# A change to a kernel

A Trainium2 kernel in raw Bass. Each change is traced through the code before it is run; then its result is given, and at the end why.

## The inputs

From the reference program:

~~~python
D_MODEL = 1024
BATCH = 1
SEQ = 512
DEPTH = 2
DEC_BATCH = 8
DEC_SEQ = 16
PAST_LEN = 256
CHUNK = 64
Q_BLOCK = 128
N_A = DEPTH // 2
N_B = DEPTH - N_A
SB_HEADS = 16
SB_HEAD_DIM = D_MODEL // SB_HEADS
SB_WIDTH = SB_HEADS * SB_HEAD_DIM
DA_HEADS = 8
DA_HEAD_DIM = D_MODEL // (2 * DA_HEADS)
DA_V_DIM = 2 * DA_HEAD_DIM
DA_WIDTH = DA_HEADS * DA_V_DIM
DA_QK_WIDTH = DA_HEADS * 2 * DA_HEAD_DIM
ROT_DIM = DA_HEAD_DIM // 4
ROPE_THETA = 500000.0
NORM_EPS = 1e-6
MASK_VALUE = -1e30
kernel_name = "yoco_stickbreak_diffattn_stream_step"
_drawn_inputs = setup_inputs
def setup_inputs(seed: int = 0) -> dict:
    key = jax.random.key(seed)
    ks = jax.random.split(key, 32)
    f32 = jnp.float32
    D = D_MODEL
    sd = D ** -0.5
    def nrm(k, shape, s=1.0):
        return jax.random.normal(k, shape, f32) * s
    def gain(k, shape):
        return 1.0 + 0.05 * jax.random.normal(k, shape, f32)
    return {
        "x_prompt": nrm(ks[0], (BATCH, SEQ, D)),
        "x_sample": nrm(ks[1], (DEC_BATCH, DEC_SEQ, D)),
        "c_prompt": nrm(ks[2], (BATCH, D)),
        "c_sample": nrm(ks[3], (DEC_BATCH, D)),
        "cache_a_k": nrm(ks[4], (N_A, DEC_BATCH, PAST_LEN, SB_HEADS, SB_HEAD_DIM)),
        "cache_a_v": nrm(ks[5], (N_A, DEC_BATCH, PAST_LEN, SB_HEADS, SB_HEAD_DIM)),
        "cache_b_k": nrm(ks[6], (DEC_BATCH, PAST_LEN, DA_HEADS, 2, DA_HEAD_DIM)),
        "cache_b_v": nrm(ks[7], (DEC_BATCH, PAST_LEN, DA_HEADS, DA_V_DIM)),
        "ln_pre_a": gain(ks[8], (N_A, D)),
        "ln_post_a": gain(ks[9], (N_A, D)),
        "mod_w_a": nrm(ks[10], (N_A, D, 3 * D), sd),
        "mod_b_a": nrm(ks[11], (N_A, 3 * D), 0.02),
        "w_in_a": nrm(ks[12], (N_A, D, 4 * SB_WIDTH), sd),
        "w_out_a": nrm(ks[13], (N_A, SB_WIDTH, D), SB_WIDTH ** -0.5),
        "ln_kv": gain(ks[14], (D,)),
        "mod_w_kv": nrm(ks[15], (D, 2 * D), sd),
        "mod_b_kv": nrm(ks[16], (2 * D,), 0.02),
        "w_kv_b": nrm(ks[17], (D, DA_QK_WIDTH + DA_WIDTH), sd),
        "ln_pre_b": gain(ks[18], (N_B, D)),
        "ln_post_b": gain(ks[19], (N_B, D)),
        "mod_w_b": nrm(ks[20], (N_B, D, 3 * D), sd),
        "mod_b_b": nrm(ks[21], (N_B, 3 * D), 0.02),
        "w_in_b": nrm(ks[22], (N_B, D, DA_QK_WIDTH + DA_WIDTH), sd),
        "w_out_b": nrm(ks[23], (N_B, DA_WIDTH, D), DA_WIDTH ** -0.5),
        "lambda_q1": nrm(ks[24], (N_B, DA_HEAD_DIM), 0.1),
        "lambda_k1": nrm(ks[25], (N_B, DA_HEAD_DIM), 0.1),
        "lambda_q2": nrm(ks[26], (N_B, DA_HEAD_DIM), 0.1),
        "lambda_k2": nrm(ks[27], (N_B, DA_HEAD_DIM), 0.1),
        "subln_b": gain(ks[28], (N_B, DA_V_DIM)),
    }
def setup_inputs(seed=0):
    import zlib
    import numpy as np
    out = dict(_drawn_inputs(seed))
    spreads = {}
    factors = {'mod_b_kv': 2.701, 'lambda_q1': 5.746, 'lambda_k1': 8.0}
    for name, (base, spread) in spreads.items():
        noise = np.random.default_rng([zlib.crc32(name.encode()), seed]).standard_normal(out[name].shape)
        drawn = base * np.exp(spread * noise) if base else spread * noise
        out[name] = __import__('jax').numpy.asarray(drawn.astype(out[name].dtype))
    for name, factor in factors.items():
        out[name] = (out[name] * factor).astype(out[name].dtype)
    return out
~~~

## The kernel

This version passes the check below. Parts that the changes do not touch are left out, as marked.

~~~python
import math
from contextlib import ExitStack
import numpy as np
import concourse.bass as bass
from concourse import mybir
from concourse.alu_op_type import AluOpType as ALU
F32 = mybir.dt.float32
BF16 = mybir.dt.bfloat16
F32R = mybir.dt.float32r
ACT = mybir.ActivationFunctionType
AX = mybir.AxisListType
P = 128
D = 1024
KT = D // P
SEQ = 512
NT = SEQ // P
NSEQ = 8
NEW = 16
TT = NT + 1
TOK = TT * P
PAST = 256
PK = PAST // P
KEYS = PAST + NEW
PAIRS = 8
HD = 64
NC = 512
ROWS = 1 + NSEQ
SCALE = HD ** -0.5
# ... lines 29 to 32 left out
LAMBDA_INIT = 0.8 - 0.6 * math.exp(-0.3)
# ... lines 34 to 36 left out
C_ID, C_SEL, C_EXP, C_EXS, C_COS, C_SIN, C_M0, C_M1 = 0, 128, 137, 265, 393, 433, 473, 474
# ... lines 38 to 50 left out
        pos = (P * i + p) if i < NT else PAST + p % NEW
# ... lines 52 to 65 left out
def build(nc, i, o):
    ctx = ExitStack()
    with ctx:
        def sb(name, shape, dt=F32):
            return ctx.enter_context(nc.sbuf_tensor(name, shape, dt))
        def sem(name):
            return ctx.enter_context(nc.semaphore(name))
        arena = sb("arena", [P, 141 * KB])
# ... lines 74 to 78 left out
        X, RA, RB, RC, RD, KN = (region(20) for _ in range(6))
        WR, RH = region(16), region(5)
# ... lines 81 to 86 left out
        def cut(r, a, /, **dims):
            names = " ".join(dims)
            return sub(r, a, math.prod(dims.values())).rearrange(f"p ({names}) -> p {names}", **dims)
        hhl = sb("h_parts", [P, 2, KT, TOK], F32R)
        whl = sb("w_parts", [P, 2, 2, 2 * NC], F32R)
# ... lines 92 to 103 stand in the diff
        lnT = sb("lnT", [P, 3, KT])
        biasT = sb("biasT", [P, 6, KT])
        ss = sb("ss", [P, 2 * TT])
        rstd = sb("rstd", [P, 2 * TT])
        small = sb("small", [P, 64])
        ysq = sb("ysq", [P, 2, TT])
        yvar = sb("yvar", [P, 3, TT])
        neglam = sb("neglam", [P, 1])
        sgn = sb("sgn", [P, 1])
        osum = sb("osum", [P, TT * PAIRS])
        subs = sb("subs", [P, 1])
# ... lines 115 to 120 stand in the diff
        xh, h32a = tok(KN), feat(RB)
        kT, qT, gT, v, knat, qnat = feat(RA), feat(RB), feat(RC), tok(RD), tok(KN), tok(RC)
        xh2, hkv32, hb32 = tok(RC), feat(RD), feat(RB)
# ... lines 124 to 147 left out
        ps = [ctx.enter_context(nc.psum_tensor(f"bank{b}", [P, NC], F32)) for b in range(8)]
# ... lines 149 to 171 left out
        def piece(w, c, s):
            return w.rearrange("(k p) n -> p k n", p=P)[:, 2 * s:2 * s + 2, NC * c:NC * (c + 1)]
# ... lines 174 to 179 left out
        SL = 4
        A0, YA, B0, YB = 0, 6, 8, 14
        dst_of = {"ak": knat, "av": v, "aq": qnat, "bk": kbn, "bv": vb, "bq": qbn}
        freed, count = {}, {"act": 0, "dve": 0}
        for ci, (kind, _, _) in enumerate(chunks):
# ... lines 185 to 190 left out
        mods = [("a", i["mod_w_a"][0], c) for c in range(6)] + [("kv", i["mod_w_kv"], c) for c in range(4)] \
            + [("b", i["mod_w_b"][0], c) for c in range(6)]
        order = [0, 2, 1, 3, 4, 5, 14, 15, 6, 7, 8, 9, 10, 11, 12, 13]
        tasks, task_end = [], []
        for pos, m in enumerate(order):
            tasks += [(pos, r) for r in range(1 if mods[m][2] < 4 else 2)]
            task_end.append(len(tasks))
# ... lines 198 to 209 stand in the diff
        s_w, s_mw = [sem(f"weights_in{b}") for b in range(2)], [sem(f"mod_weights_in{b}") for b in range(2)]
        s_whi, s_wlo, s_wu = sem("w_high"), sem("w_low"), sem("w_slot_used")
# ... lines 212 to 219 stand in the diff
        s_hhi, s_hlo, s_hhs, s_hls = sem("h_high"), sem("h_low"), sem("h_high_samples"), sem("h_low_samples")
        s_stored = {n: sem("stored_" + n) for n in ("ak", "av", "bk", "bv")}
        s_rot = sem("rotated")
        s_yv, s_ysr, s_yr, s_ys, s_x2, s_x2p, s_xr, s_xs = (sem(n) for n in (
            "y_variance", "y_sqrt", "y_rstd", "y_scaled", "x_updated_dve", "x_updated_pool", "x_back", "x_spilled"))
        s_gact, s_gate = sem("gate_silu"), sem("gated")
# ... lines 226 to 250 left out
        def wait_read(eng, ci, t):
            for e, v_ in freed[ci, t]:
                eng.wait_ge({"act": s_pjA, "dve": s_pjV}[e], v_)
        def wait_chunk_read(eng, ci):
            for t in (TT - 2, TT - 1):
                wait_read(eng, ci, t)
# ... lines 257 to 263 stand in the diff
                  ("og", ALL[2:] + ALL[:2], (5, 6, 7))]
        tr_of, uses = {}, []
# ... lines 266 to 274 stand in the diff
            return sum(e in u for u, _ in uses[:n + 1])
        def wait_tr_read(eng, n):
            for e in uses[n][0]:
                eng.wait_ge({"act": s_trA, "dve": s_trV}[e], tr_done(n, e))
        def wait_group_read(eng, st, grp):
            wait_tr_read(eng, next(n for n, g in tr_of[st] if g == grp))
        def wait_stage_read(eng, st):
            n = tr_of[st][-1][0]
            for e, s_ in (("act", s_trA), ("dve", s_trV)):
                if tr_done(n, e):
                    eng.wait_ge(s_, tr_done(n, e))
        def tr_dst(dst, grp):
            kind, k = grp
# ... lines 288 to 297 stand in the diff
            beside.setdefault((YB, k), []).append(("og", idx))
        for idx in range(len(ALL)):
            beside.setdefault((A0 + 2, idx + 1) if idx < 7 else (A0 + 3, idx - 6), []).append(("ka", idx))
            beside.setdefault((YB - 2, idx // 2), []).append(("kb", idx))
        for idx in range(len(HALVES[0])):
            beside.setdefault((YA - 1, idx + 1), []).append(("q1a", idx))
            beside.setdefault((YB - 1, idx + 3), []).append(("q1b", idx))
# ... lines 305 to 314 stand in the diff
                wait_slot_used(eng, SL * 11 + k // 2)
            else:
# ... lines 317 to 325 stand in the diff
            return [g for k in (2 * (n % SL), 2 * (n % SL) + 1) for g in beside.get((n // SL, k), []) if g[0] in tr_out]
        block = ctx.enter_context(nc.Block())
        @block.sync
# ... lines 329 to 371 stand in the diff
                        .then_inc(s_gw[l][b], 16)
# ... lines 373 to 517 left out
        def _(act):
            for s in (a_sig, a_at, c_sig, c_krA, c_at, c_or, b_p, b_wt, b_or, d_p, d_krA, d_wtr, d_or, s_osq,
                      *d_out, *s_ghi, *s_gr):
                act.sem_inc(s, HEAD)
# ... lines 522 to 540 stand in the diff
                    return
                act.wait_ge(s_w[n % 2], 16 * (n // 2 + 1))
                if n >= 2:
                    wait_slot_used(act, n - 2)
                nc.scalar.activation(whl[:, n % 2, 0, :], wraw[n % 2], ACT.Copy).then_inc(s_whi, 1)
            def h_high(name, k):
                split_ready(act, name, k)
                n = h_columns(name)
                nc.scalar.activation(hhi[:, k, n], h_src[name][:, k, n], ACT.Copy).then_inc(s_hhi, 1)
# ... lines 550 to 579 left out
            def stream(c0, c1, split=1, ahead=0):
                for n in range(SL * c0, SL * c1):
                    if SL * c0 + split <= n + 1 < SL * c1 + ahead:
                        w_high(n + 1)
                    for stage, idx in beside_slot(n):
                        read_group(stage, idx, tr_out[stage])
                    if n % SL == SL - 1:
                        read(n // SL)
                    if n // SL == 11:
                        for k in range(2 * (n % SL), 2 * (n % SL) + 2):
                            h_high("b", k)
# ... lines 591 to 613 stand in the diff
                act.wait_ge(s_g[l], p * 2 + (HEAD - 2))
                nc.scalar.activation(whl[:, b, 0, :], wraw[b], ACT.Copy).then_inc(s_ghi[l], 1)
            def read_g(l, p, half):
                act.wait_ge(s_g[l], p * 2 + (HEAD + half + 1))
                nc.scalar.activation(gT[:, p, 320 * half:320 * (half + 1)], ps[7][:, 0:320], ACT.Copy).then_inc(s_gr[l], 1)
# ... lines 619 to 701 left out
            stream(YA, B0, split=2, ahead=1)
# ... lines 703 to 714 stand in the diff
                act.wait_ge(b_t, p * NT + (HEAD + u - 1))
                for c in range(2):
                    nc.scalar.activation(pr[:, u % 2, c, 0:w], ps[2 * (u % 2) + c][:, 0:w], ACT.Exp,
                                         bias=small[:, 16 + 4 * u + c:17 + 4 * u + c], scale=SCALE,
                                         accum_out=small[:, 32 + 4 * u + c:33 + 4 * u + c]).then_inc(b_p, 1)
# ... lines 720 to 728 left out
            def pair_b(p, b, more):
                for u in range(NT):
# ... lines 731 to 737 left out
                    if u == 1:
                        read_g(1, p, 0)
                        if more:
# ... lines 741 to 746 stand in the diff
                read_group("q2b", idx, qbT)
# ... lines 748 to 817 left out
        def _(dve):
            chain = [0]
            def link(ins):
                chain[0] += 1
                ins.then_inc(s_dve, 1)
                dve.wait_ge(s_dve, chain[0])
            for s in (a_ex, a_mul, a_or, c_ex, c_mul, c_od, c_krV, b_mx, b_nb, b_rc, b_c1, b_w, d_mx, d_nb, d_rc, d_rs,
# ... lines 825 to 840 stand in the diff
                if m < 4:
# ... lines 842 to 853 stand in the diff
                    bias = biasT[:, vi, k].unsqueeze(2).to_broadcast([P, 4, ROWS])
                    src = mod_bank(n)[:, 0:4 * ROWS].rearrange("p (k r) -> p k r", k=4)
                    if vi % 2 == 0:
                        nc.vector.tensor_tensor(dst, src, bias, ALU.add).then_inc(s_mdone, 1)
                    else:
                        link(nc.vector.tensor_tensor(dst, src, bias, ALU.add))
                        ln = lnT[:, vi // 2, k].unsqueeze(2).to_broadcast([P, 4, ROWS])
# ... lines 861 to 869 left out
            def w_low(n):
                if n >= SL * len(chunks):
                    return
                dve.wait_ge(s_whi, n + 1)
                nc.vector.tensor_tensor(whl[:, n % 2, 1, :], wraw[n % 2], whl[:, n % 2, 0, :].bitcast(F32), ALU.subtract)\
                    .then_inc(s_wlo, 1)
            def h_low(name, k):
                dve.wait_ge(s_hhi, H_BASE[name] + k + 1)
                n = h_columns(name)
                nc.vector.tensor_tensor(hlo[:, k, n], h_src[name][:, k, n], hhi[:, k, n].bitcast(F32), ALU.subtract)\
                    .then_inc(s_hlo, 1)
# ... lines 881 to 917 left out
            def stream(c0, c1, split=1, ahead=0):
                for n in range(SL * c0, SL * c1):
                    ci, s = divmod(n, SL)
                    if SL * c0 + split <= n + 1 < SL * c1 + ahead:
                        w_low(n + 1)
                    if n == SL * (YB - 1):
                        wait_chunk_read(dve, YB - 2)
# ... lines 925 to 989 stand in the diff
                x1, x2 = h4[:, :, :, 0:HALF], h4[:, :, :, HALF:ROT]
# ... lines 991 to 996 left out
                link(nc.vector.tensor_tensor(tm[2], x1, sn, ALU.mult))
# ... lines 998 to 1004 stand in the diff
            def g_low(l, p, b):
# ... lines 1006 to 1008 left out
            def scan(p, u):
# ... lines 1010 to 1012 left out
                st = stay[:, u % 4, w - 1:0:-1]
# ... lines 1014 to 1088 left out
            for k in range(KT):
# ... lines 1090 to 1095 left out
                if k == 1:
                    w_low(SL * YA + 1)
# ... lines 1098 to 1104 stand in the diff
                dve.wait_ge(s_tr, n + 1)
                if kind == "p":
                    dve.wait_ge(s_trA, tr_done(n, "act"))
                    prompt_affine(hb32, n, k, 4).then_inc(s_trV, 1)
# ... lines 1109 to 1115 stand in the diff
            wait_chunk_read(dve, YB - 1)
            rotate(qbn, gate0, PAIRS, 2 * PAIRS)
# ... lines 1118 to 1140 left out
            def pair_b(p, b, more):
                for u in range(NT):
# ... lines 1143 to 1146 left out
                        maxes(p, u + 2)
# ... lines 1148 to 1153 stand in the diff
            maxes(0, 1)
# ... lines 1155 to 1237 left out
        def _(pe):
# ... lines 1239 to 1246 left out
            def second(n):
                pos, r = tasks[n]
                pe.wait_ge(s_msum, sum_of(pos) + 1)
                if n:
                    pe.wait_ge(s_mdone, n)
                m, c, bank = msum(sum_of(pos)), mods[order[pos]][2], mod_bank(n)
                rows = slice(0, P) if pos < 4 else slice(HD * (pos % 2), HD * (pos % 2) + HD)
                if c < 4:
                    for f in range(4):
                        last = mm(bank[:, ROWS * f:ROWS * (f + 1)], m[rows, P * f:P * (f + 1)],
                                  const[rows, C_SEL:C_SEL + ROWS], start=True, stop=True)
                else:
                    c0 = (C_EXP, C_EXS)[r]
# ... lines 1260 to 1282 stand in the diff
                src = tr_src[stage]
                n, (kind, k) = tr_of[stage][idx]
                same = [m for m in range(n) if uses[m][1] == uses[n][1]]
                if same:
# ... lines 1287 to 1297 stand in the diff
            natural_ready = {"ka": lambda: wait_chunk_read(pe, A0 + 1), "q1a": lambda: wait_chunk_read(pe, YA - 2),
                             "kb": lambda: pe.wait_ge(s_rot, 1), "q1b": lambda: pe.wait_ge(s_rot, 2)}
            def project(ci, name):
# ... lines 1301 to 1307 left out
                for k, t in steps:
                    s, kk = divmod(k, 2)
                    n = SL * ci + s
                    if t == 0:
                        if kk == 0:
                            pe.wait_ge(s_wlo, n + 1)
                        for stage, idx in beside.get((ci, k), []):
                            if idx == 0:
# ... lines 1316 to 1334 stand in the diff
                        wait_read(pe, ci - 1, t)
                    w = [whl[:, n % 2, a, :].rearrange("p (k n) -> p k n", k=2)[:, kk, :] for a in range(2)]
                    tt = slice(P * t, P * (t + 1))
# ... lines 1338 to 1364 stand in the diff
                second(n)
# ... lines 1366 to 1589 left out
def kernel(**inputs):
# ... lines 1591 to 1606 left out
    ins = {n: nc.dram_tensor(f"in_{n}", x.shape, F32, kind="ExternalInput").ap() for n, x in arrays.items()}
    outs = {n: nc.dram_tensor(f"out_{n}", shape, F32, kind="ExternalOutput").ap() for n, shape in _OUTS}
    ins["x_scratch"] = nc.dram_tensor("x_scratch", (P, TT, D), F32, kind="Internal").ap()
    ins["o_scratch"] = nc.dram_tensor("o_scratch", (NSEQ, NEW, 2, 4, P), F32, kind="Internal").ap()
# ... lines 1611 to 1613 left out
~~~

## The check

Each version is built for the chip and then run in the instruction-level simulator with its race detector on. The run must end, and the outputs must be finite and agree with the reference within bounds. A version can fail by a data race, a semaphore race, a deadlock, NaN or inf, wrong values, a read of memory that it has not written, or a refusal by the build. The simulator fills memory that was never written with NaN and refuses most reads of bytes that still belong to an earlier tile.

## Change 1, to the kernel above

~~~diff
--- before.py
+++ after.py
@@ -92,12 +92,11 @@
         hhi, hlo = hhl[:, 0], hhl[:, 1]
         x = tok(X)
         wraw = [sub(WR, 4 * b, 2 * NC) for b in range(2)]
-        mraw = [cut(WR, 8 + 4 * b, k=2, n=NC) for b in range(2)]
         G = [sb(f"gate_{l}", [P, 2, D]) for l in "ab"]
         modT = sb("modT", [P, 6, KT, ROWS])
         const = sb("const", [P, C_N])
         ident = const[:, C_ID:C_ID + P]
-        maskf = cut(WR, 12, n=3 * P + NEW)
+        maskf = cut(RD, 16, n=3 * P + NEW)
         maskb = sb("maskb", [P, 2 * P + NEW + P], BF16)
         mask_sb, mask_da = maskb[:, 0:P], maskb[:, P:2 * P]
         mask_new, identb = maskb[:, 2 * P:2 * P + NEW], maskb[:, 2 * P + NEW:]
@@ -115,6 +114,7 @@
         first = [cut(r, 0, k=KT, n=NC) for r in (RA, RB, RC, RD)]
         cT, cin = cut(RH, 0, k=KT, r=32), cut(RH, 1, k=KT, r=ROWS)
         lamv = cut(RH, 1.5, a=4, d=HD)
+        mraw = [cut(r, a, k=2, n=2 * NC) for r, a in ((WR, 8), (RC, 0), (X, 0))]
         gvec = [[sub(X, 8 * l + 4 * b, D) for b in range(2)] for l in range(2)]
         def msum(m):
             return sub(RH, 3, NC) if m % 2 == 0 else sub(RC, 16, NC) if m < 4 else sub(X, 16, NC)
@@ -198,12 +198,25 @@
         def sum_of(pos):
             return pos if pos < 4 else 4 + (pos - 4) // 2
         def mod_bank(n):
-            return ps[7] if n >= 2 else ps[2 + n]
-        def sum_bank(m):
-            return ps[m] if m < 2 else ps[7] if m < 4 else ps[5]
+            return ps[7] if n >= 4 else ps[5]
         def tasks_of(ci):
-            return [n for n, (pos, _) in enumerate(tasks) if 0 <= ci < 6 and pos in (4 + 2 * ci, 5 + 2 * ci)]
-        s_const, s_mask, s_x, s_c, s_vec = sem("const_in"), sem("mask_in"), sem("x_in"), sem("c_in"), sem("vectors_in")
+            return [n for n, (pos, _) in enumerate(tasks) if pos in (4 + 2 * ci, 5 + 2 * ci)]
+        BATCHES = SL * YA
+        steps_of_mods = sorted([(n, 1) for n in range(2, BATCHES)] + [(12, 0), (18, 0)])
+        batch_at = {step: m for m, step in enumerate(steps_of_mods)}
+        summed_at, task_at = {}, {}
+        slot = 0
+        for ci in range(YA):
+            end = steps_of_mods[SL * ci + SL - 1][0]
+            summed_at[end] = ci
+            for n in tasks_of(ci):
+                slot = max(slot, end) + 1
+                if slot < BATCHES:
+                    task_at[slot] = n
+        def batch_buffer(m):
+            return mraw[0] if m % 2 == 0 else mraw[1] if m < 12 else mraw[2]
+        s_const, s_mask, s_c, s_vec, s_lam_in = (sem(n) for n in ("const_in", "mask_in", "c_in", "vectors_in", "lambda_in"))
+        s_x = [sem(f"x_in{t}") for t in range(TT)]
         s_maskb, s_silu_c, s_cz, s_lam, s_lamx = (sem(n) for n in (
             "masks_cast", "silu_c", "c_zeroed", "lambda_dots", "lambda_exp"))
         s_gb, s_first = sem("gate_vectors_in"), [sem(f"first_in{n}") for n in range(4)]
@@ -212,8 +225,8 @@
         s_mu, s_macc, s_msum, s_mout, s_mdone = (sem(n) for n in (
             "mod_slot_used", "mod_first_summed", "mod_partial_read", "mod_out", "mod_read"))
         s_dve = sem("dve_chain")
-        s_ss, s_var, s_sqrt, s_rstd, s_xh, s_xhA = (sem(n) for n in (
-            "squares_summed", "variance", "sqrt_done", "rstd_ready", "normed_dve", "normed_act"))
+        s_ss, s_var, s_sqrt, s_rstd, s_xh0, s_xh, s_xhA = (sem(n) for n in (
+            "squares_summed", "variance", "sqrt_done", "rstd_ready", "normed_first", "normed_dve", "normed_act"))
         NORM_DVE, NORM_ACT = (4, 0, 2), (1, 3)
         s_tr, s_trA, s_trV = sem("transposed"), sem("transposed_read_act"), sem("transposed_read_dve")
         s_pj, s_pjA, s_pjV = sem("projected"), sem("projected_read_act"), sem("projected_read_dve")
@@ -257,7 +270,8 @@
         ALL = [("s", 0), ("s", 1)] + [("p", k) for k in range(KT)]
         MIXED = [("s", 0)] + [("p", k) for k in range(4)] + [("s", 1)] + [("p", k) for k in range(4, KT)]
         HALVES = [[("s", j)] + [("p", 4 * j + k) for k in range(4)] for j in range(2)]
-        STAGES = [("xa", MIXED, (6, 7, 6, 7, 6, 6, 7, 6, 7, 6)), ("ka", ALL, (6,)),
+        QUARTERS = [g for q in range(4) for g in (("q", q), ("p", 2 * q), ("p", 2 * q + 1))]
+        STAGES = [("xa", QUARTERS, (6, 7)), ("ka", ALL, (6,)),
                   ("q1a", HALVES[0], (6,)), ("q2a", HALVES[1], (4, 5, 6)),
                   ("xb", MIXED, (5, 6, 7)), ("kb", ALL, (5, 6, 7)),
                   ("q1b", HALVES[0], (5, 6, 7)), ("q2b", HALVES[1], (4, 5, 6, 7)),
@@ -266,9 +280,8 @@
         for st, groups, banks in STAGES:
             tr_of[st] = []
             for g, grp in enumerate(groups):
-                affine = st in ("xa", "xb")
-                engines = ["dve"] if (affine and grp[0] == "s") or st == "og" else ["act", "dve"] if st == "xb" \
-                    else [("act", "dve")[g % 2]]
+                engines = ["dve"] if (st == "xb" and grp[0] == "s") or st == "og" or grp[0] == "q" else ["act"] if st == "xa" \
+                    else ["act", "dve"] if st == "xb" else [("act", "dve")[g % 2]]
                 tr_of[st].append((len(uses), grp))
                 uses.append((engines, banks[g % len(banks)]))
         def tr_done(n, e):
@@ -288,10 +301,15 @@
             return dst[:, k, 0:SEQ] if kind == "p" else dst[:, 4 * k:4 * k + 4, SEQ:TOK]
         def tr_bank(n, grp):
             b = ps[uses[n][1]]
+            if grp[0] == "q":
+                return b[:, 0:2 * P].rearrange("p (a n) -> p a n", a=2)
             return b[:, :] if grp[0] == "p" else b[:, :].rearrange("p (a n) -> p a n", a=4)
         beside = {}
-        for k, idx in ((0, 4), (1, 5), (4, 7), (4, 8), (5, 9)):
+        for k, idx in ((0, 2), (1, 3), (2, 5), (3, 6), (4, 8), (5, 9), (6, 11)):
             beside.setdefault((A0, k), []).append(("xa", idx))
+        start_steps = {(1, 0): [("first", 1)], (1, 2): [("second", 1)], (1, 3): [("turn", 4)],
+                       (2, 2): [("first", 2)], (3, 1): [("second", 2)], (3, 3): [("turn", 7)],
+                       (4, 0): [("first", 3)], (4, 3): [("second", 3)], (5, 2): [("turn", 10)]}
         for k, idx in ((0, 5), (0, 6), (1, 7), (2, 8), (2, 9)):
             beside.setdefault((B0, k), []).append(("xb", idx))
         for k, idx in ((0, 4), (0, 5), (1, 6), (1, 7), (3, 8), (3, 9)):
@@ -305,10 +323,12 @@
         H_BASE = {"xa": 0, "ya": KT, "kv": 2 * KT, "b": 3 * KT, "yb": 4 * KT}
         h_src = {"xa": h32a, "ya": feat(RB), "kv": hkv32, "b": hb32, "yb": gT}
         def split_ready(eng, name, k):
-            if name in ("xa", "kv"):
-                st = "xa" if name == "xa" else "xb"
-                wait_group_read(eng, st, ("p", k))
-                wait_group_read(eng, st, ("s", k // 4))
+            if name == "xa":
+                wait_group_read(eng, "xa", ("p", k))
+                wait_group_read(eng, "xa", ("q", k // 2))
+            elif name == "kv":
+                wait_group_read(eng, "xb", ("p", k))
+                wait_group_read(eng, "xb", ("s", k // 4))
             elif name == "ya":
                 eng.wait_ge(s_gate, k + 1)
             elif name == "b":
@@ -317,9 +337,7 @@
                 wait_group_read(eng, "og", ("p", k))
         def h_columns(name):
             return slice(0, SEQ if name == "yb" else TOK)
-        def split_behind(stage, idx):
-            if stage == "xa":
-                return {2: (0,), 3: (1,), 4: (2, 3), 6: (4,), 7: (5,), 8: (6,), 9: (7,)}.get(idx, ())
+        def split_behind(idx):
             return {2: (0,), 3: (1,), 4: (2,), 5: (3,), 7: (4,), 8: (5,), 9: (6, 7)}.get(idx, ())
         tr_out = {"ka": kT, "q1a": qT, "kb": kbT, "q1b": qbT}
         def beside_slot(n):
@@ -329,43 +347,55 @@
         def _(sp):
             sp.dma_start(cin, i["cT"]).then_inc(s_c, 16)
             sp.dma_start(const[:, :], i["consts"]).then_inc(s_const, 16)
-            sp.dma_start(first[0], i["mod_w_a"][0].rearrange("(k p) n -> p k n", p=P)[:, :, 0:NC]).then_inc(s_first[0], 16)
-            sp.dma_start(x[:, 0:NT, :], i["x_prompt"].rearrange("b (t p) n -> p (b t) n", p=P)).then_inc(s_x, 16)
-            sp.dma_start(x[:, NT, :], i["x_sample"].rearrange("s q n -> (s q) n")).then_inc(s_x, 16)
-            sp.dma_start(maskf, i["masks"]).then_inc(s_mask, 16)
+            x_rows = i["x_prompt"].rearrange("b (t p) n -> p (b t) n", p=P)
+            for t in range(TT):
+                sp.dma_start(x[:, t, :], x_rows[:, t, :] if t < NT else i["x_sample"].rearrange("s q n -> (s q) n"))\
+                    .then_inc(s_x[t], 16)
             sp.dma_start(lnT[:, :, :], i["lnT"]).then_inc(s_vec, 16)
             sp.dma_start(biasT[:, :, :], i["biasT"]).then_inc(s_vec, 16)
-            sp.dma_start(lamv, i["lam"].partition_broadcast(P)).then_inc(s_vec, 16)
-            sp.dma_start(subs[:, :], i["subln_b"].rearrange("a (n b) -> (a n) b", b=1)).then_inc(s_vec, 16)
-            def load_first(n):
-                cols = slice(NC * order[n], NC * (order[n] + 1))
-                sp.dma_start(first[n], i["mod_w_a"][0].rearrange("(k p) n -> p k n", p=P)[:, :, cols]).then_inc(s_first[n], 16)
+            def load_first(q):
+                for a in range(2):
+                    cols = slice(D * a + 2 * P * q, D * a + 2 * P * (q + 1))
+                    sp.dma_start(first[q][:, :, 2 * P * a:2 * P * (a + 1)],
+                                 i["mod_w_a"][0].rearrange("(k p) n -> p k n", p=P)[:, :, cols]).then_inc(s_first[q], 16)
             def load(n):
                 ci, s = divmod(n, SL)
                 if n >= 2:
                     sp.wait_ge(s_wlo, n - 1)
                 sp.dma_start(wraw[n % 2].rearrange("p (k n) -> p k n", k=2), piece(chunks[ci][1], chunks[ci][2], s))\
                     .then_inc(s_w[n % 2], 16)
-            load_first(1)
-            load(0)
-            load(1)
-            load_first(2)
-            load_first(3)
-            sp.wait_ge(s_xhA, len(NORM_ACT))
-            sp.wait_ge(s_xh, len(NORM_DVE))
+            def load_batch(m):
+                ci, s = divmod(m, SL)
+                if m >= 2:
+                    sp.wait_ge(s_mu, m - 1)
+                if m == 1:
+                    sp.wait_ge(s_macc, 3)
+                if m == 13:
+                    sp.wait_ge(s_mdone, task_end[5])
+                _, w, c = mods[order[4 + 2 * ci]]
+                sp.dma_start(batch_buffer(m), w.rearrange("(k p) n -> p k n", p=P)[:, 2 * s:2 * s + 2, NC * c:NC * (c + 2)])\
+                    .then_inc(s_mw[m % 2], 16)
+            for q in range(4):
+                load_first(q)
+                if q < 3:
+                    load(q)
+            sp.dma_start(maskf, i["masks"]).then_inc(s_mask, 16)
+            sp.dma_start(lamv, i["lam"].partition_broadcast(P)).then_inc(s_lam_in, 16)
+            sp.dma_start(subs[:, :], i["subln_b"].rearrange("a (n b) -> (a n) b", b=1)).then_inc(s_lam_in, 16)
+            load_batch(0)
+            load(3)
+            load_batch(1)
+            sp.wait_ge(s_xh0, TT)
             for l, (bias, ln) in enumerate(((i["mod_b_a"], i["ln_post_a"]), (i["mod_b_b"], i["ln_post_b"]))):
                 sp.dma_start(gvec[l][0], bias[0, 2 * D:3 * D].partition_broadcast(P)).then_inc(s_gb, 16)
                 sp.dma_start(gvec[l][1], ln[0].partition_broadcast(P)).then_inc(s_gb, 16)
-            sp.wait_ge(s_maskb, 1)
-            for n in range(SL * YA):
-                ci, s = divmod(n, SL)
-                if n >= 1:
-                    sp.wait_ge(s_mu, n)
-                for b in range(2):
-                    m = order[4 + 2 * ci + b]
-                    sp.dma_start(mraw[b], piece(mods[m][1], mods[m][2], s)).then_inc(s_mw[b], 16)
-                if 2 <= n + 2 < SL * YA:
+            for n in range(2, SL * YA):
+                if n + 2 < SL * YA:
                     load(n + 2)
+                for kk in range(2):
+                    m = batch_at.get((n + 1, kk), 0)
+                    if m > 1:
+                        load_batch(m)
             def gates(l, slots):
                 def one(p, b):
                     sp.dma_start(wraw[b].rearrange("p (k n) -> p k n", k=KT), gcols[l][:, :, bass.ts(p, P)])\
@@ -522,19 +552,21 @@
             act.wait_ge(s_c, 16)
             act.wait_ge(s_cz, 1)
             nc.scalar.activation(cT[:, :, 0:ROWS], cin, ACT.Silu).then_inc(s_silu_c, 1)
-            act.wait_ge(s_lam, 1)
-            nc.scalar.activation(small[:, 2:4], small[:, 0:2], ACT.Exp).then_inc(s_lamx, 1)
-            def square_sums(stage, dst, ready):
+            def x_square(stage, dst, t):
+                nc.scalar.activation(dst[:, t, :], x[:, t, :], ACT.Square,
+                                     accum_out=ss[:, TT * stage + t:TT * stage + t + 1]).then_inc(s_ss, 1)
+            def x_root(a, b, n):
+                act.wait_ge(s_var, n)
+                nc.scalar.activation(ss[:, a:b], ss[:, a:b], ACT.Sqrt).then_inc(s_sqrt, 1)
+            def square_sums(dst):
                 for t in range(TT):
-                    ready(t)
-                    nc.scalar.activation(dst[:, t, :], x[:, t, :], ACT.Square,
-                                         accum_out=ss[:, TT * stage + t:TT * stage + t + 1]).then_inc(s_ss, 1)
-                act.wait_ge(s_var, stage + 1)
-                nc.scalar.activation(ss[:, TT * stage:TT * (stage + 1)], ss[:, TT * stage:TT * (stage + 1)],
-                                     ACT.Sqrt).then_inc(s_sqrt, 1)
-                act.wait_ge(s_rstd, stage + 1)
+                    act.wait_ge(s_x2, t + 1)
+                    act.wait_ge(s_x2p, t + 1)
+                    x_square(1, dst, t)
+                x_root(TT, 2 * TT, TT + 1)
+                act.wait_ge(s_rstd, TT + 1)
                 for t in NORM_ACT:
-                    nc.scalar.activation(dst[:, t, :], x[:, t, :], ACT.Copy, scale=rstd[:, TT * stage + t:TT * stage + t + 1])\
+                    nc.scalar.activation(dst[:, t, :], x[:, t, :], ACT.Copy, scale=rstd[:, TT + t:TT + t + 1])\
                         .then_inc(s_xhA, 1)
             def w_high(n):
                 if n >= SL * len(chunks):
@@ -591,23 +623,30 @@
             def affine(dst, k, bank, vs):
                 nc.scalar.activation(dst, bank, ACT.Identity, bias=modT[:, vs, k, 0:1], scale=modT[:, vs + 1, k, 0:1])\
                     .then_inc(s_trA, 1)
-            act.wait_ge(s_x, 32)
-            square_sums(0, xh, lambda t: None)
+            for t in range(TT):
+                act.wait_ge(s_x[t], 16)
+                x_square(0, xh, t)
+                if t:
+                    x_root(t - 1, t, t)
+            x_root(NT, TT, TT)
             w_high(0)
-            w_high(1)
-            def modulate(stage, name, dst, vs):
-                for idx, (n, (kind, k)) in enumerate(tr_of[stage]):
-                    if stage == "xa" and idx in (0, 5):
-                        act.wait_ge(s_mdone, 2 if idx == 0 else 4)
+            for n, (kind, k) in tr_of["xa"]:
+                if kind == "q":
+                    act.wait_ge(s_mdone, k + 1)
+                else:
+                    act.wait_ge(s_tr, n + 1)
+                    affine(h32a[:, k, 0:SEQ], k, tr_bank(n, (kind, k)), 0)
+                    h_high("xa", k)
+                    if k % 2 and k < KT - 1:
+                        w_high(k // 2 + 1)
+            stream(A0, YA, SL)
+            def modulate(dst):
+                for idx, (n, (kind, k)) in enumerate(tr_of["xb"]):
                     if "act" in uses[n][0]:
                         act.wait_ge(s_tr, n + 1)
-                        affine(dst[:, k, 0:SEQ], k, tr_bank(n, (kind, k)), vs)
-                    for k_ in split_behind(stage, idx):
-                        h_high(name, k_)
-                    if stage == "xa" and idx == 4:
-                        w_high(2)
-            modulate("xa", "xa", h32a, 0)
-            stream(A0, YA, 3)
+                        affine(dst[:, k, 0:SEQ], k, tr_bank(n, (kind, k)), 2)
+                    for k_ in split_behind(idx):
+                        h_high("kv", k_)
             act.wait_ge(s_stored["ak"], 32)
             def g_high(l, p, b):
                 act.wait_ge(s_gw[l][b], (p - b) * 8 + 16)
@@ -703,12 +742,13 @@
             y_root(0, NT)
             y_scale(0, NT - 1)
             y_scale(0, NT)
-            square_sums(1, xh2, lambda t: (act.wait_ge(s_x2, t + 1), act.wait_ge(s_x2p, t + 1)))
+            square_sums(xh2)
             w_high(SL * B0 + 1)
-            modulate("xb", "kv", hkv32, 2)
+            modulate(hkv32)
             act.wait_ge(s_xs, 16 * TT)
             stream(B0, YB, 2)
             act.wait_ge(s_stored["bk"], 32)
+            act.wait_ge(s_lam, 1)
             def exps(p, u):
                 w = P * (NT - u)
                 act.wait_ge(b_nb, p * NT + (HEAD + u + 1))
@@ -741,6 +781,7 @@
                             g_high(1, p + 1, 1 - b)
                 read_o(p, NT - 1)
                 read_g(1, p, 1)
+            nc.scalar.activation(small[:, 2:4], small[:, 0:2], ACT.Exp).then_inc(s_lamx, 1)
             g_high(1, 0, 0)
             exps(0, 0)
             for idx in range(len(HALVES[1])):
@@ -825,16 +866,15 @@
                       d_cm, d_krV, s_oss, *s_glo):
                 dve.sem_inc(s, HEAD)
             nc.vector.memset(cT[:, :, ROWS:32], 0.0).then_inc(s_cz, 1)
-            def norm(stage, dst):
-                a, b = TT * stage, TT * (stage + 1)
+            def inverse_root(a, b, n):
                 dve.wait_ge(s_ss, b)
                 nc.vector.tensor_scalar(ss[:, a:b], ss[:, a:b], 1.0 / D, EPS, ALU.mult, ALU.add).then_inc(s_var, 1)
-                dve.wait_ge(s_sqrt, stage + 1)
+                dve.wait_ge(s_sqrt, n)
                 nc.vector.reciprocal(rstd[:, a:b], ss[:, a:b]).then_inc(s_rstd, 1)
-                dve.wait_ge(s_rstd, stage + 1)
-                for t in NORM_DVE:
-                    nc.vector.tensor_scalar(dst[:, t, :], x[:, t, :], rstd[:, a + t:a + t + 1], None, ALU.mult)\
-                        .then_inc(s_xh, 1)
+                dve.wait_ge(s_rstd, n)
+            def normed(stage, dst, t, done):
+                a = TT * stage + t
+                nc.vector.tensor_scalar(dst[:, t, :], x[:, t, :], rstd[:, a:a + 1], None, ALU.mult).then_inc(done, 1)
             def read_partial(m):
                 if m >= 2:
                     dve.wait_ge(s_mout, task_end[m - 2 if m < 6 else 2 * m - 7])
@@ -842,12 +882,21 @@
                     dve.wait_ge(s_macc, m + 1)
                 else:
                     dve.wait_ge(s_mu, SL * (m - 3))
-                nc.vector.tensor_copy(msum(m), sum_bank(m)[:, :]).then_inc(s_msum, 1)
+                nc.vector.tensor_copy(msum(m), ps[5][:, :]).then_inc(s_msum, 1)
             def finish_task(n):
                 pos, r = tasks[n]
                 group, _, c = mods[order[pos]]
                 dve.wait_ge(s_mout, n + 1)
-                if c < 4:
+                if pos < 4:
+                    k = slice(2 * pos, 2 * pos + 2)
+                    sh, sc = (mod_bank(n)[:, 2 * ROWS * a:2 * ROWS * (a + 1)].rearrange("p (k r) -> p k r", k=2) for a in range(2))
+                    b0, b1, ln = (t_[:, a, k].unsqueeze(2).to_broadcast([P, 2, ROWS]) for t_, a in ((biasT, 0), (biasT, 1), (lnT, 0)))
+                    scale = modT[:, 1, k, :]
+                    link(nc.vector.tensor_tensor(scale, sc, b1, ALU.add))
+                    link(nc.vector.tensor_scalar(scale, scale, 1.0, None, ALU.add))
+                    link(nc.vector.tensor_tensor(scale, scale, ln, ALU.mult))
+                    nc.vector.tensor_tensor(modT[:, 0, k, :], sh, b0, ALU.add).then_inc(s_mdone, 1)
+                elif c < 4:
                     vi = {"a": 0, "kv": 2, "b": 4}[group] + c // 2
                     k = slice(4 * (c % 2), 4 * (c % 2) + 4)
                     dst = modT[:, vi, k, :]
@@ -925,65 +974,52 @@
                         rotate(qbn, gate0, 0, PAIRS)
                     for stage, idx in beside_slot(n):
                         read_group(stage, idx, tr_out[stage])
-                    todo = tasks_of(ci - 1) if ci < YA else []
-                    if s < len(todo):
-                        finish_task(todo[s])
+                    if n in task_at:
+                        finish_task(task_at[n])
                     if s == SL - 1:
                         read(ci)
-                        if ci < YA:
-                            read_partial(4 + ci)
+                    if n in summed_at:
+                        read_partial(4 + summed_at[n])
                     if ci == 11:
                         h_low("b", 2 * s)
                         h_low("b", 2 * s + 1)
                     if n == SL * 10 - 1:
                         wait_chunk_read(dve, 9)
                         rotate(kbn, gate0, 0, 2 * PAIRS)
-            dve.wait_ge(s_vec, 64)
-            link(nc.vector.tensor_tensor(lamv[:, 0:3:2, :], lamv[:, 0:3:2, :], lamv[:, 1:4:2, :], ALU.mult))
-            nc.vector.tensor_reduce(small[:, 0:2], lamv[:, 0:3:2, :], AX.X, ALU.add).then_inc(s_lam, 1)
-            dve.wait_ge(s_lamx, 1)
-            link(nc.vector.tensor_tensor(small[:, 10:11], small[:, 3:4], small[:, 2:3], ALU.subtract))
-            link(nc.vector.tensor_scalar(neglam[:, :], small[:, 10:11], -LAMBDA_INIT, None, ALU.add))
-            dve.wait_ge(s_const, 16)
-            link(nc.vector.scalar_tensor_tensor(sgn[:, :], const[:, C_M1:C_M1 + 1], neglam[:, 0:1],
-                                                const[:, C_M0:C_M0 + 1], ALU.mult, ALU.add))
-            link(nc.vector.tensor_scalar(subs[:, :], subs[:, :], 1.0 - LAMBDA_INIT, None, ALU.mult))
-            read_partial(0)
-            finish_task(0)
-            dve.wait_ge(s_x, 32)
-            norm(0, xh)
-            dve.wait_ge(s_mask, 16)
-            nc.vector.tensor_copy(maskb[:, :], maskf).then_inc(s_maskb, 1)
-            read_partial(1)
-            finish_task(1)
+            for t in range(TT):
+                inverse_root(t, t + 1, t + 1)
+                normed(0, xh, t, s_xh0)
             def sample_affine(dst, n, j, vs):
-                k = slice(4 * j, 4 * j + 4)
+                w = 2 if vs == 0 else 4
+                k = slice(w * j, w * (j + 1))
                 d = dst[:, k, SEQ:TOK].rearrange("p k (s q) -> p k s q", s=NSEQ)
-                src = ps[uses[n][1]][:, :].rearrange("p (k s q) -> p k s q", k=4, q=NEW)
-                sc, sh = (modT[:, vs + a, k, 1:ROWS].unsqueeze(3).to_broadcast([P, 4, NSEQ, NEW]) for a in (1, 0))
+                src = ps[uses[n][1]][:, 0:P * w].rearrange("p (k s q) -> p k s q", k=w, q=NEW)
+                sc, sh = (modT[:, vs + a, k, 1:ROWS].unsqueeze(3).to_broadcast([P, w, NSEQ, NEW]) for a in (1, 0))
                 link(nc.vector.tensor_tensor(d, src, sc, ALU.mult))
                 return nc.vector.tensor_tensor(d, d, sh, ALU.add)
             def prompt_affine(dst, n, k, vs):
                 return nc.vector.tensor_scalar(dst[:, k, 0:SEQ], ps[uses[n][1]][:, :], modT[:, vs + 1, k, 0:1],
                                                modT[:, vs, k, 0:1], ALU.mult, ALU.add)
-            for idx, (n, (kind, k)) in enumerate(tr_of["xa"]):
-                if idx in (0, 5):
-                    dve.wait_ge(s_mdone, 2 if idx == 0 else 4)
-                if "dve" in uses[n][0]:
-                    dve.wait_ge(s_tr, n + 1)
-                    (prompt_affine if kind == "p" else sample_affine)(h32a, n, k, 0).then_inc(s_trV, 1)
-                if idx == 1:
+            dve.wait_ge(s_vec, 32)
+            for q in range(4):
+                n = tr_of["xa"][3 * q][0]
+                read_partial(q)
+                finish_task(q)
+                dve.wait_ge(s_mdone, q + 1)
+                dve.wait_ge(s_tr, n + 1)
+                sample_affine(h32a, n, q, 0).then_inc(s_trV, 1)
+                if q == 0:
                     w_low(0)
-                for k_ in split_behind("xa", idx):
-                    h_low("xa", k_)
-                if idx == 3:
-                    w_low(1)
-                if idx == 4:
-                    read_partial(2)
-                    w_low(2)
-                    finish_task(2)
-                    read_partial(3)
-                    finish_task(3)
+                h_low("xa", 2 * q)
+                h_low("xa", 2 * q + 1)
+                if q < 3:
+                    w_low(q + 1)
+            dve.wait_ge(s_mask, 16)
+            nc.vector.tensor_copy(maskb[:, :], maskf).then_inc(s_maskb, 1)
+            dve.wait_ge(s_lam_in, 32)
+            link(nc.vector.tensor_tensor(lamv[:, 0:3:2, :], lamv[:, 0:3:2, :], lamv[:, 1:4:2, :], ALU.mult))
+            nc.vector.tensor_reduce(small[:, 0:2], lamv[:, 0:3:2, :], AX.X, ALU.add).then_inc(s_lam, 1)
+            link(nc.vector.tensor_scalar(subs[:, :], subs[:, :], 1.0 - LAMBDA_INIT, None, ALU.mult))
             def rotate(a, tmp, c0, c1):
                 c = c1 - c0
                 h4 = a[:, :, HD * c0:HD * c1].rearrange("p t (k d) -> p t k d", d=HD)
@@ -998,7 +1034,7 @@
                 link(nc.vector.tensor_tensor(x1, tm[0], tm[1], ALU.subtract))
                 link(nc.vector.tensor_tensor(tm[0], x2, cs, ALU.mult))
                 nc.vector.tensor_tensor(x2, tm[2], tm[0], ALU.add).then_inc(s_rot, 1)
-            stream(A0, YA, 3)
+            stream(A0, YA, SL)
             for n in tasks_of(YA - 1):
                 finish_task(n)
             dve.wait_ge(s_stored["ak"], 32)
@@ -1098,7 +1134,9 @@
             h_low("ya", KT - 1)
             stream(YA, B0, split=2, ahead=1)
             residual(0, NT)
-            norm(1, xh2)
+            inverse_root(TT, 2 * TT, TT + 1)
+            for t in NORM_DVE:
+                normed(1, xh2, t, s_xh)
             for idx, (n, (kind, k)) in enumerate(tr_of["xb"]):
                 if idx == 5:
                     w_low(SL * B0 + 1)
@@ -1109,7 +1147,7 @@
                 else:
                     sample_affine(hkv32, n, k, 2)
                     sample_affine(hb32, n, k, 4).then_inc(s_trV, 1)
-                for k_ in split_behind("xb", idx):
+                for k_ in split_behind(idx):
                     h_low("kv", k_)
             dve.wait_ge(s_xs, 16 * TT)
             stream(B0, YB, 2)
@@ -1148,6 +1186,12 @@
                     elif more:
                         maxes(p + 1, u - 2)
             maxes(0, 0)
+            dve.wait_ge(s_lamx, 1)
+            dve.wait_ge(s_const, 16)
+            link(nc.vector.tensor_tensor(small[:, 10:11], small[:, 3:4], small[:, 2:3], ALU.subtract))
+            link(nc.vector.tensor_scalar(neglam[:, :], small[:, 10:11], -LAMBDA_INIT, None, ALU.add))
+            link(nc.vector.scalar_tensor_tensor(sgn[:, :], const[:, C_M1:C_M1 + 1], neglam[:, 0:1],
+                                                const[:, C_M0:C_M0 + 1], ALU.mult, ALU.add))
             g_low(1, 0, 0)
             for idx in range(len(HALVES[1])):
                 read_group("q2b", idx, qbT)
@@ -1260,23 +1304,24 @@
                     last = mm(bank[:, :], const[rows, c0:c0 + P], m[rows], start=True, stop=True)
                 last.then_inc(s_mout, 1)
             def first_mod(n):
-                pe.wait_ge(s_first[n], 16)
-                if n == 3:
-                    pe.wait_ge(s_mdone, 3)
+                pe.wait_ge(s_first[n], 32)
+                if n:
+                    pe.wait_ge(s_mdone, n)
                 for kk in range(2):
                     for j in range(4):
-                        last = mm(sum_bank(n)[32 * j:32 * j + 32, :], cT[:, 4 * kk + j, :], first[n][:, 4 * kk + j, :],
+                        last = mm(ps[5][32 * j:32 * j + 32, :], cT[:, 4 * kk + j, :], first[n][:, 4 * kk + j, :],
                                   start=kk == 0, stop=kk == 1)
                 last.then_inc(s_macc, 1)
-            def side_mods(ci, s):
-                n = SL * ci + s
-                if s == 0 and ci:
+            def side_mods(m):
+                ci, s = divmod(m, SL)
+                if s == 0:
                     pe.wait_ge(s_msum, 4 + ci)
+                    pe.wait_ge(s_mdone, 4)
+                pe.wait_ge(s_mw[m % 2], 16 * (m // 2 + 1))
                 for b in range(2):
-                    pe.wait_ge(s_mw[b], 16 * (n + 1))
                     for kk in range(2):
                         j = 2 * b + kk
-                        last = mm(ps[5][32 * j:32 * j + 32, :], cT[:, 2 * s + kk, :], mraw[b][:, kk, :],
+                        last = mm(ps[5][32 * j:32 * j + 32, :], cT[:, 2 * s + kk, :], batch_buffer(m)[:, kk, NC * b:NC * (b + 1)],
                                   start=s == 0, stop=s == SL - 1, skip_group_check=True)
                 last.then_inc(s_mu, 1)
             def turn(stage, idx):
@@ -1287,11 +1332,13 @@
                     wait_tr_read(pe, same[-1])
                 if stage == "og":
                     pe.wait_ge(s_og, NT if kind == "p" else TT)
-                for b in range(4):
-                    t, f = (b, k) if kind == "p" else (NT, 4 * k + b)
-                    if stage in ("xa", "xb"):
+                for b in range(2 if kind == "q" else 4):
+                    t, f = (b, k) if kind == "p" else (NT, (2 if kind == "q" else 4) * k + b)
+                    if stage == "xa":
+                        pe.wait_ge(s_xh0, t + 1)
+                    if stage == "xb":
                         ready, mine = (s_xh, NORM_DVE) if t in NORM_DVE else (s_xhA, NORM_ACT)
-                        pe.wait_ge(ready, len(mine) * int(stage == "xb") + mine.index(t) + 1)
+                        pe.wait_ge(ready, mine.index(t) + 1)
                     last = tp(ps[uses[n][1]][:, P * b:P * (b + 1)], src[:, t, P * f:P * (f + 1)], ident)
                 last.then_inc(s_tr, 1)
             tr_src = {"xa": xh, "ka": knat, "q1a": qnat, "q2a": qnat, "xb": xh2, "kb": kbn, "q1b": qbn, "q2b": qbn, "og": obuf}
@@ -1316,19 +1363,13 @@
                                 natural_ready[stage]()
                             turn(stage, idx)
                         pe.wait_ge(s_hlo, H_BASE[name] + k + 1)
-                    if ci == A0:
-                        if (k, t) == (1, 0):
-                            wait_tr_read(pe, tr_of["xa"][3][0])
-                            first_mod(2)
-                        elif (k, t) == (2, 0):
-                            second(2)
-                        elif (k, t) == (2, 3):
-                            first_mod(3)
-                        elif (k, t) == (3, 1):
-                            second(3)
-                        elif (k, t) == (3, 4):
-                            pe.wait_ge(s_mdone, 4)
-                            turn("xa", 6)
+                    for what, n_ in start_steps.get((k, t), []) if ci == A0 else []:
+                        if what == "first":
+                            first_mod(n_)
+                        elif what == "second":
+                            second(n_)
+                        else:
+                            turn("xa", n_)
                     if t == NT and name == "yb":
                         pe.wait_ge(s_hls, k // 4 + 1)
                     if k == 0 and ci:
@@ -1338,27 +1379,22 @@
                     last = parts(ps[t][:, :], (hhi[:, k, tt], hlo[:, k, tt]), w, k == 0, k == KT - 1)
                     if k == KT - 1:
                         last.then_inc(s_pj, 1)
-                    if kk == 0 or t < NT:
+                    if t < NT:
                         continue
-                    if s < SL - 1:
+                    if kk and s < SL - 1:
                         last.then_inc(s_wu, 1)
-                    if ci < YA:
-                        side_mods(ci, s)
-                    todo = tasks_of(ci - 1) if ci < YA else []
-                    if s < len(todo):
-                        if todo[s] == 4:
+                    if (n, kk) in batch_at:
+                        side_mods(batch_at[n, kk])
+                    if kk and n in task_at:
+                        if task_at[n] == 4:
                             wait_stage_read(pe, "xa")
-                        second(todo[s])
+                        second(task_at[n])
             pe.wait_ge(s_silu_c, 1)
             pe.wait_ge(s_const, 16)
+            turn("xa", 0)
+            turn("xa", 1)
             first_mod(0)
             second(0)
-            first_mod(1)
-            turn("xa", 0)
-            turn("xa", 1)
-            second(1)
-            turn("xa", 2)
-            turn("xa", 3)
             for ci in range(A0, YA):
                 project(ci, "xa")
             for n in tasks_of(YA - 1):
~~~

### Trace

1. The diff, hunk by hunk.
 - `mraw` moves to three 8 KB buffers: WR+8, RC+0 and X+0. `maskf` moves from WR+12 to RD+16.
 - `mod_bank` becomes ps[5] for n<4 and ps[7] after. Sum banks all become ps[5].
 - New schedule tables appear: `steps_of_mods`, `batch_at`, `summed_at`, `task_at`. `s_x` becomes five semaphores, with new `s_lam_in` and `s_xh0`.
 - Stage "xa" becomes `QUARTERS` of (q, p, p) on banks 6 and 7, with the DVE reading q and ACT reading p.
 - `beside` and `start_steps` place the first three later quarters inside chunk A0.
 - SP: per-tile x loads, `load_first` by quarter in two DMAs, and `load_batch`.
 - ACT and DVE: norms per tile, modulation per quarter, lambda work moved late.
 - PE: `turn 0, turn 1, first_mod(0), second(0)` before `project`; the rest inside it.

2. Norm start. ACT squares tile t after `s_x[t]` reaches 16 and increments `s_ss`. DVE `inverse_root(t, t+1, t+1)` waits `s_ss` t+1, then `s_var` releases `x_root(t, t+1, t+1)`, then `s_sqrt` releases the reciprocal. ACT squares tile 1 before rooting tile 0, while the DVE waits only for root 0, so no cycle forms. Stage 1 uses TT+1 = 6 on `s_var`, `s_sqrt` and `s_rstd`, which follows the five earlier increments. `normed` on NORM_DVE in stage 1 counts `s_xh` from 0, and `turn` for "xb" now waits `mine.index(t) + 1`; consistent.

3. Does the early pipeline deadlock? PE turn 0 (q0, bank 6) waits `s_xh0` 5; turn 1 (p0, bank 7) follows. `first_mod(0)` waits `s_first[0]` 32, two DMAs of 16. `second(0)` waits `s_msum` 1, supplied by DVE `read_partial(0)` on `s_macc` 1. `finish_task(0)` gives `s_mdone` 1. ACT then runs affine p0, and `h_high` waits for the q0 read. PE at (k=0, t=0) waits `s_wlo` 1, turns idx 2 (p1) into bank 6 after q0 is read, then waits `s_hlo` 1. DVE `h_low("xa", 1)` needs p1, which that turn supplies. At k=1 idx 3 (q1) goes to bank 7 after p0 is read. The chain advances.

4. PSUM ps[5]: sum, copy by DVE, then `second(0)` overwrites it after `s_msum` 1, and `first_mod(1)` waits `s_mdone` 1. `side_mods` at s=0 waits `s_msum` 4+ci and `s_mdone` 4. The bank handovers are ordered.

5. Batch buffers. `steps_of_mods` has 22+2 = 24 entries; m=0 is at n=2, m=9 at n=11, m=10 and 11 both at n=12, m=12 at 13, m=17 and 18 both at n=18, m=23 at 23. Buffer RC+0..8 overlaps `first[2]` (RC 0..16), and `if m == 1: sp.wait_ge(s_macc, 3)` closes that. Its last use, m=11 at n=12, precedes the reads of chunk 4 into `qnat` in RC. X+0..8 holds `gvec[0]`; m=13 waits `s_mdone` `task_end[5]` = 4+2+2 = 8, after both gate pieces of layer a. RD+16 for `maskf` lies above `first[3]`, which fills RD 0..16, and its 400·4 = 1600 bytes end below 18 KB.

6. The remaining `first` buffers: do their consumers still run before the region is reused? `first = [cut(r, 0, k=KT, n=NC) for r in (RA, RB, RC, RD)]` gives `first[1]` = RB, 8·512·4 = 16 KB from offset 0. The unchanged line `xh, h32a = tok(KN), feat(RB)` puts `h32a` in RB too. The body of `feat` is left out, but its uses index [P, KT, TOK]; in fp32 that is 8·640·4 = 20480 bytes, exactly the 20 KB region, so it starts where `first[1]` starts. Row k=0 is bytes 0..2560, k=1 is 2560..5120. `first[1]` rows of 2048 bytes at k=0, 1 and 2 lie under them.

7. What guarded this before? ACT and DVE waited `s_mdone` 2 before the first affine, and PE ran `first_mod(1)` ahead of that. That wait is removed. Now ACT waits `s_mdone` k+1 = 1 for quarter 0, then `affine(h32a[:, 0, 0:SEQ], ...)` writes RB 0..2048. DVE `sample_affine(h32a, n, 0, 0)` likewise needs only `s_mdone` 1 and writes columns 512..640 of k=0 and 1.

8. Is the DMA into `first[1]` ordered with those writes? SP issues `load_first(0)`, `load(0)`, `load_first(1)` with no wait between. The load of `first[1]` signals `s_first[1]`, and the only printed wait on it is PE's `pe.wait_ge(s_first[n], 32)` in `first_mod(1)`. Before affine p0, ACT has waited on x, on `s_w[0]` 16 (the load issued before `load_first(1)`), on `s_mdone` 1 and on `s_tr` 2; none implies `s_first[1]`. The Trainium skill's DMA page says DMA completion is not first-in-first-out for an issuing engine and that the completion semaphore is the ordering available. Even a queue-order reading would not help, since the waited loads all precede it. DMA write against ACT and DVE write of the same RB bytes: unordered.

9. Could PE have read `first[1]` before the overwrite? `first_mod(1)` sits at `(1, 0)` in `start_steps`. At t=0 the loop first runs `pe.wait_ge(s_hlo, H_BASE[name] + k + 1)` = 2. That value requires `h_low("xa", 1)`, hence `h32a` rows 0 and 1 already written. So on any schedule the read comes after the overwrite: either activations replace weight rows 0 to 2, or the late DMA lands on `h32a`. The scale and shift of quarter 1 would then also be wrong.

10. Quarters 2 and 3: `first[2]` in RC and `first[3]` in RD do not meet `h32a`, and `kT` in RA is written only from chunk A0+2 on. The damage is confined to `first[1]`.

11. The lambda move: `s_lam` is waited by ACT before layer b's attention, `s_lamx` by the DVE before `neglam`, and `s_const` there too. No fault appears in the printed lines.

12. Weighing: the start sequence moves without a cycle, and the new batch buffers have closing waits. The RB overlap is present on every schedule. Its first form is the unordered pair from step 8, the `first[1]` load against the affine writes to `h32a`, which the race detector should report before any output is compared. If it stayed silent, wrong values would follow from step 9. The forecast is a data race.

Verdict before the run: it fails with a data race (chance of passing: 4 in 100).

### Result

The version failed with a data race.

~~~text
RaceCondition: Single-core race (core 0)
WRITE(arena) without proper synchronization with prior op WRITE(arena) that updates first_in1 to 16, but this WRITE only waited on first_in1 >= 0. The prior op is SDMA packets on HWDGE queue of SP (qSPDynamicHW) engines 0,1,2,3,4,5,6,7,8,9,10,11,12,13,14,15 (#12 on engine 0).
Prior Instruction I-64 :  SP DMACopy out=[dt.float32@arena_set+10240:[[36096, 128], [512, 8], [1, 256]]] in=[dt.float32@in_mod_w_a_set+256:[[3072, 128], [393216, 8], [1, 256]]] queue=qSPDynamicHW mode=Copy oob_is_err=True cce_op=AluOpType.bypass single_packet=False ant_dge_precooked=True  update:S[first_in1]+=16
Current Instruction I-878 : ACT Activation wait:S[transposed]>=2 out=[dt.float32@arena_set+10240:[[36096, 128], [1, 512]]] in=[dt.float32@bank7_set:[[512, 128], [1, 512]], dt.float32@modT_set:[[432, 128], [1, 1]], dt.float32@modT_set+72:[[432, 128], [1, 1]], 0] func=ActivationFunctionType.Identity  update:S[transposed_read_act]++1
~~~

## Trying a fix

Step 8 found it: prior I-64 is one `load_first(1)` DMA, signalling `first_in1`, and current I-878 is `affine` on row 0 of `h32a`; both write from `arena_set+10240`, the start of RB. The repair must keep `first[1]` out of RB until quarter 1 consumes it.

~~~diff
--- before.py
+++ after.py
@@ -112,5 +112,5 @@
         osum = sb("osum", [P, TT * PAIRS])
         subs = sb("subs", [P, 1])
-        first = [cut(r, 0, k=KT, n=NC) for r in (RA, RB, RC, RD)]
+        first = [cut(r, 0, k=KT, n=NC) for r in (RB, RA, RC, RD)]
         cT, cin = cut(RH, 0, k=KT, r=32), cut(RH, 1, k=KT, r=ROWS)
         lamv = cut(RH, 1.5, a=4, d=HD)
~~~

RB now holds `first[0]`, whose loads and reads precede `s_mdone` 1 through `first_mod(0)`, `s_macc`, `s_msum` and `second(0)`; both first writers of `h32a` wait for that. `first[1]` moves to RA, read at `(1, 0)` of chunk A0, well before `kT` is filled from A0+2. No space or count changes. The remaining risk is a second fault in the schedule of batches or in left-out users of RA or `small`; the printed waits look complete. Chance of passing: 84 in 100.

The patched version passed the check.

The run confirms the swap in the simulator; the patched version was not run on a chip. It cures the fault: `first[0]` is consumed before RB is rewritten, and `first[1]` sits in RA. It adds no wait and gives up no part of the change. "must keep `first[1]` out of RB" is too strong: `first_mod(1)` moved ahead of `project`, with both first writers of `h32a` waiting for `s_macc` 2, would also separate them.

## Why change 1 failed

Deciding rule, from the Trainium skill's DMA page: only the full completion count shows that data has landed; issue order does not. Before the change, `s_mdone` 2 ahead of the first affine protected RB.

A chip could be harmed (not run): weights that land before the writes are overwritten, and a load landing between writes and split spoils `h32a`. There is no harm only if each part of the load that lies over row 0 or 1 of `h32a` lands after that row's split.

The trace in hindsight. The forecast was right. Steps 6 to 9 decided it: the RB overlap, the reduced `s_mdone` wait, the missing wait on `s_first[1]`, and the read held behind `s_hlo` 2. Recounted: 8·640·4 = 20480 bytes, 24 batches, `task_end[5]` = 8, and mask 1600 bytes all hold. Step 9 is false in one sentence: if the load lands after the writes, `first_mod(1)` still waits for `s_first[1]` 32 and reads landed weights, so the scale and shift of quarter 1 go wrong only where the activations overwrite weights that landed earlier. For a chip, step 12's fallback, that wrong values would follow, is too strong, because a load that lands wholly after `h_low("xa", 1)` finds rows 0 and 1 of `h32a` already split, and the later rows are written only after `s_mdone` 2.

Step 6 inferred the start of `h32a` from the uses of `feat`, whose body is left out; both instructions at `arena_set+10240` settle that. Step 5 assumed, from a left-out chunk list, that `qnat` is first written in chunk 4; the failing run does not settle it, though the patched version passed with the same use of RC for odd batches 1 to 11.

To carry over. When a change splits a start phase into finer pieces and lowers a wait count, list each region that holds both a later piece's input load and an earlier piece's output, and find the wait that still separates them.
